# A change to a kernel

A Trainium2 kernel in raw Bass. Each change is traced through the code before it is run; then its result is given, and at the end why.

## The inputs

From the reference program:

~~~python
D_MODEL = 1024
BATCH = 1
SEQ = 256
DEPTH = 2
N_MIXERS = 2
N_RWKV_LAYERS = (DEPTH + 1) // 2
N_GMLP_LAYERS = DEPTH // 2
N_MEM = 256
RWKV_HEAD = 64
RWKV_HEADS = D_MODEL // RWKV_HEAD
LORA_DECAY = 64
LORA_AAA = 64
LORA_GATE = 160
GN_EPS = 64e-5
GMLP_CHUNK = 128
GMLP_WIDTH = 2 * D_MODEL
GMLP_GROUP_DIM = 128
GMLP_GROUPS = GMLP_WIDTH // GMLP_GROUP_DIM
XATTN_HEADS = 4
XATTN_HEAD_DIM = D_MODEL // XATTN_HEADS
D_FF = 2816
RMS_EPS = 1e-6
N_A_LAYERS = DEPTH // 2
N_B_LAYERS = DEPTH - N_A_LAYERS
A_HEADS = 8
A_KEY_DIM = 128
A_VAL_DIM = D_MODEL // A_HEADS
A_FORGET_DIM = A_HEADS * A_KEY_DIM
A_VAL_WIDTH = A_HEADS * A_VAL_DIM
A_IN_WIDTH = 2 * A_FORGET_DIM + 2 * A_VAL_WIDTH
A_CHUNK = 64
B_WINDOWS = (128, 512, 2048)
B_DILATIONS = (1, 4, 16)
B_GROUPS = 3
B_HEADS = 16
B_HEAD_DIM = D_MODEL // B_HEADS
B_QKV_WIDTH = B_GROUPS * B_HEADS * B_HEAD_DIM
B_BLOCK = 128
NUM_BUCKETS = 32
MAX_DISTANCE = 2048
EPS = 1e-6
_drawn_inputs = setup_inputs
def setup_inputs(seed=0):
    out = dict(first_inputs(seed))
    for name, value in second_inputs(seed + 1).items():
        if name != "x":
            out[name + "_2"] = value
    return out
def setup_inputs(seed=0):
    import zlib
    import numpy as np
    out = dict(_drawn_inputs(seed))
    spreads = {}
    factors = {'mem_norm': 4.624,
     'xattn_norm': 7.285,
     'rwkv_w1': 3.633,
     'rwkv_w2': 3.595,
     'rwkv_k_k': 2.846,
     'rwkv_ln_b': 6.795,
     'gmlp_v_norm': 5.664,
     'k_gain_2': 4.108,
     'b_q_gain_2': 3.857}
    for name, (base, spread) in spreads.items():
        noise = np.random.default_rng([zlib.crc32(name.encode()), seed]).standard_normal(out[name].shape)
        drawn = base * np.exp(spread * noise) if base else spread * noise
        out[name] = __import__('jax').numpy.asarray(drawn.astype(out[name].dtype))
    for name, factor in factors.items():
        out[name] = (out[name] * factor).astype(out[name].dtype)
    return out
~~~

## The kernel

This version passes the check below. Parts that the changes do not touch are left out, as marked.

~~~python
from contextlib import ExitStack
import math
import numpy as np
import concourse.bass as bass
from concourse import mybir
F32 = mybir.dt.float32
F32R = mybir.dt.float32r
I32 = mybir.dt.int32
ALU = mybir.AluOpType
ACT = mybir.ActivationFunctionType
AX = mybir.AxisListType
P = 128
T = 256
D = 1024
NC = D // P
F = 2816
FC = F // P
RING = 4
# ... lines 19 to 25 left out
    def done(self, ins, label):
        ins.then_inc(self.sem, 1)
        self.n += 1
        self.counts[label] = self.n
    def wait(self, eng, label):
        eng.wait_ge(self.sem, self.counts.get(label, 1))
# ... lines 32 to 38 left out
    at, out = 0, {}
# ... lines 40 to 54 left out
HEAD = 64
GROUPS = 3
# ... lines 57 to 95 left out
    st = []
# ... lines 97 to 122 left out
    base, row = 0, {8: 0, WIDE: 0}
    for s in out:
        s.base, s.row = base, row[s.width]
# ... lines 126 to 162 left out
        self.hi = sb("hi", [P, RING, WIDE * P], F32R)
        self.lo = sb("lo", [P, RING, WIDE * P], F32R)
# ... lines 165 to 173 left out
        self.base = -(-nc.sbuf_base // 64) * 64
# ... lines 175 to 195 left out
        self.bank = [ctx.enter_context(nc.psum_tensor(f"bank{b}", [P, 512], F32)) for b in range(8)]
# ... lines 197 to 200 left out
        self.slab_used = sem("slab_used")
        self.banks_freed = sem("banks_freed")
        self.h_hi, self.h_lo = sem("h_hi_ready"), sem("h_lo_ready")
        self.kv_hi, self.kv_lo = sem("kv_hi_ready"), sem("kv_lo_ready")
# ... lines 205 to 224 left out
        self.act_done = Steps(sem("mixer_activations"), counts.setdefault("mixer_activations", {}))
# ... lines 226 to 228 left out
    def at(self, name, offset, shape, dt=F32):
# ... lines 230 to 239 left out
class Shared:
# ... lines 241 to 294 left out
    def pe_slab(self, pe, s, bank, moving, ready=None, chunks=range(NC), first=True, whole=True, spare=3, parted=False):
        k, q = self.k, s % RING
        pe.wait_ge(k.lo_ready, s + 1)
        pe.wait_ge(k.banks_freed, RING + s + 1 - spare)
        out = bank[:, :T]
        for kc in chunks:
            if ready:
                ready(kc)
            xh, xl = moving(kc)
            wh, wl = (w[:, q, kc * P:(kc + 1) * P] for w in (k.hi, k.lo))
            last = kc == NC - 1
            pe.matmul(out, wh, xh, start=first and kc == 0, stop=False)
            if parted and kc == 3:
                self.pe_parted(pe, out, wh, xl)
            else:
                pe.matmul(out, wh, xl, start=False, stop=False)
            mm = pe.matmul(out, wl, xh, start=False, stop=last)
        if whole:
            mm.then_inc(k.slab_used, 1)
    def pe_keep_awake(self, pe, n, weights, moving=None):
# ... lines 315 to 325 left out
    def act_stage(self, act, st, follow=None, between=None, split_first=False):
# ... lines 327 to 335 left out
    def pe_stage(self, pe, st, moving, ready, between=None, after_first=None, rest=False, chunks_first=False, pair=False, entry=False):
        k = self.k
        def first_pair(middle):
            for chunks in (range(st.width - 1), range(st.width - 1, st.width)):
                if chunks.start and middle:
                    middle()
                for q in range(2):
# ... lines 343 to 346 left out
                    for kc in chunks:
                        ready(0, kc)
                        xh, xl = moving(0, kc)
                        wh, wl = (w[:, q, kc * P:(kc + 1) * P] for w in (k.hi, k.lo))
# ... lines 351 to 353 left out
                    if last:
                        mm.then_inc(k.slab_used, 1)
        def body(i, skip=0, parted=False):
            for q in range(skip, RING):
                s, kg = st.base + RING * i + q, q % st.per_tile
                pe.wait_ge(k.lo_ready, s + 1)
                if kg == 0:
                    pe.wait_ge(k.banks_freed, s + 1)
                out = k.bank[q - kg][:, :T]
                for kc in range(st.width):
                    if q < st.per_tile:
                        ready(kg, kc)
                    xh, xl = moving(kg, kc)
                    wh, wl = (w[:, q, kc * P:(kc + 1) * P] for w in (k.hi, k.lo))
# ... lines 368 to 374 left out
                mm.then_inc(k.slab_used, 1)
        def by_chunks():
            for kc in range(st.width):
                ready(0, kc)
                for q in range(RING):
                    if kc == 0:
                        pe.wait_ge(k.lo_ready, st.base + q + 1)
                        pe.wait_ge(k.banks_freed, st.base + q + 1)
                    xh, xl = moving(0, kc)
                    wh, wl = (w[:, q, kc * P:(kc + 1) * P] for w in (k.hi, k.lo))
# ... lines 385 to 387 left out
                    if kc == st.width - 1:
                        mm.then_inc(k.slab_used, 1)
# ... lines 390 to 429 left out
    def pe_first_stage(self, pe, st, pair=False, norm=None):
# ... lines 431 to 435 left out
        self.pe_stage_h(pe, st, entry=True)
    def pe_stage_h(self, pe, st, after_first=None, rest=False, pair=False, entry=False):
        k, n = self.k, self.split_n["pe"] - NC
        self.pe_stage(pe, st, lambda kg, kc: (k.Hh[:, kc, :], k.Hl[:, kc, :]),
                      lambda kg, kc: pe.wait_ge(k.h_lo, n + kc + 1), after_first=after_first, rest=rest, pair=pair, entry=entry)
    def dve_project(self, dve, st, dest, scaled=True, before=None, between=None):
# ... lines 442 to 444 left out
        def body(i, ahead):
            for q in range(RING):
                s = st.base + RING * i + q
                dve.wait_ge(k.slab_used, s + 1)
# ... lines 449 to 454 left out
                ins.then_inc(k.banks_freed, 1)
                self.dve_lo(dve, s + RING, q, ahead)
        run(dve, st, body, between)
    def prep(self, eng, e, src, gain, c, split=True, square=True, wait=None):
        k, twice = self.k, gain == "final_norm"
        ns, nq = self.split_n[e] + c, self.square_n[e] + c
        scale = k.both_gains[:, c:c + 1] if twice else k.v1(gain, c)
        if e == "act":
            if wait:
                wait(c)
            if split:
                if twice:
                    eng.wait_ge(k.both_ready, 2)
                eng.activation(k.Hh[:, c, :], src[:, c, :], ACT.Copy, scale=scale).then_inc(k.h_hi, 1)
# ... lines 469 to 472 left out
            if twice:
                if c >= 2:
                    eng.wait_ge(k.fsq_added, c - 1)
                eng.activation(k.FSQ[:, c % 2, :], src[:, c, :], ACT.Square, scale=k.v1(gain, c)).then_inc(k.fsq_ready, 1)
        else:
            if split:
                eng.wait_ge(k.h_hi, ns + 1)
                eng.scalar_tensor_tensor(k.Hl[:, c, :], src[:, c, :], scale,
                                         k.Hh[:, c, :].bitcast(F32), ALU.mult, ALU.subtract).then_inc(k.h_lo, 1)
# ... lines 482 to 510 left out
    def act_resid(self, act, st, gain, keys=False):
        k, split = self.k, gain not in UNSPLIT
        for c in range(NC):
# ... lines 514 to 518 left out
            if gain:
                self.prep(act, "act", k.X, gain, c, split,
                          wait=lambda _: act.wait_ge(k.banks_freed, RING + s + st.per_tile))
# ... lines 522 to 530 left out
    def dve_resid(self, dve, st, coef, gain, keys=False):
        k, split = self.k, gain not in UNSPLIT
        late = st.per_tile == 1
        def prepare(c):
            dve.wait_ge(k.banks_freed, RING + st.base + (c + 1) * st.per_tile)
            self.prep(dve, "dve", k.X, gain, c, split)
        for c in range(NC):
            s = st.base + c * st.per_tile
            dve.wait_ge(k.slab_used, s + st.per_tile)
            dve.scalar_tensor_tensor(k.X[:, c, :], k.bank[s % RING][:, :T], coef, k.X[:, c, :],
                                     ALU.mult, ALU.add).then_inc(k.banks_freed, st.per_tile)
# ... lines 542 to 552 left out
    def norm(self, eng, e, then=None):
# ... lines 554 to 560 left out
        elif e == "act":
# ... lines 562 to 564 left out
            eng.activation(k.STD[:], k.bank[4][:, :T], ACT.Sqrt, bias=k.col(C_EPS), scale=1.0 / D).then_inc(k.std_ready, 1)
# ... lines 566 to 571 left out
    def norm_twice(self, eng, e, then=None):
# ... lines 573 to 579 left out
        elif e == "act":
            eng.wait_ge(k.ss_ready, n + 1)
            eng.wait_ge(k.rstd_ready, n)
            eng.activation(k.STD[:], k.bank[4][:, :T], ACT.Sqrt, bias=k.both_gains[:, NC:NC + 1], scale=1.0 / D).then_inc(k.std_ready, 1)
            eng.activation(k.FSTD[:], k.bank[4][:, T:], ACT.Sqrt, bias=k.col(C_EPS), scale=1.0 / D).then_inc(k.fstd_ready, 1)
# ... lines 585 to 598 left out
    def norm_exp(self, eng, e):
        k, n = self.k, self.norm_n[e]
        if e == "act":
            eng.wait_ge(k.ss_ready, n + 1)
            eng.activation(k.STD[:], k.bank[4][:, :T], ACT.Ln, bias=k.col(C_EPS), scale=1.0 / D).then_inc(k.std_ready, 1)
            eng.wait_ge(k.std_ready, n + 1)
            eng.activation(k.R[:], k.STD[:], ACT.Exp, scale=-0.5).then_inc(k.rstd_ready, 1)
        self.norm_n[e] += 1
class FeedForward:
    def __init__(self, sh, name, order, nxt, keys_next=False, keys_now=False, normed_twice=False):
        self.sh, self.k, self.n, self.next_gain = sh, sh.k, order, nxt
# ... lines 610 to 614 left out
        sh, k = self.sh, self.k
# ... lines 616 to 621 left out
        done = 2 + FC * self.n
# ... lines 623 to 625 left out
    def act(self, act):
        sh, k, st = self.sh, self.k, self.st_in
# ... lines 628 to 630 left out
        def body(i, ahead, split_before=False):
            for j in range(2):
# ... lines 633 to 642 left out
                act.activation(k.Ah[:, bass.ds(m, 1), :].rearrange("p a t -> p (a t)"), k.act32[:, j, :],
                               ACT.Copy).then_inc(k.ah_ready, 1)
# ... lines 645 to 650 left out
    def dve(self, dve):
        sh, k, st = self.sh, self.k, self.st_in
# ... lines 653 to 661 left out
        def body(i, ahead, split_before=False, entry_banks=False):
            for j in range(2):
# ... lines 664 to 666 left out
                dve.wait_ge(k.slab_used, s + 1)
# ... lines 668 to 671 left out
                dve.wait_ge(k.slab_used, s + 2)
                dve.wait_ge(k.a_ready, g + 1)
                dve.tensor_tensor(k.up[:, j, :], up_bank[:, :T], k.R[:], ALU.mult).then_inc(k.banks_freed, 2)
                dve.wait_ge(k.silu_done, g + 3)
                dve.wait_ge(k.banks_freed, RING + s + 2)
# ... lines 677 to 694 left out
class Memory:
    def __init__(self, sh):
        self.sh, self.k, self.st = sh, sh.k, sh.stage["mem_kv"]
        k = sh.k
        self.M = k.at("mem_x", 88 * KB, [P, NC, T])
        self.VT = k.at("mem_vt", k.A0 + 8 * KB, [P, NC, T])
    def pe_half(self, pe, i):
        sh, k, n = self.sh, self.k, self.sh.split_n["pe"]
        s, half = i // 2, i % 2
        sh.pe_slab(pe, self.st.base + s, k.bank[s], lambda kc: (k.Hh[:, kc, :], k.Hl[:, kc, :]),
                   (lambda kc: pe.wait_ge(k.h_lo, n + kc + 1)) if s == 0 else None, chunks=range(4 * half, 4 * half + 4),
                   first=half == 0, whole=half == 1, spare=RING)
    def pe_rest(self, pe):
        sh = self.sh
        sh.split_n["pe"] += NC
        sh.pe_stage_h(pe, self.st, rest=True)
    def pe_values(self, pe):
        k = self.k
        for b in range(4):
            pe.wait_ge(k.banks_freed, RING + self.st.base + NC + 2 * b + 2)
# ... lines 715 to 729 left out
        st = self.st
        self.sh.act_hi(act, st.base + s + RING, s % RING, st.width if s + RING < st.slabs else st.ahead, (st.base + s) // RING + 1)
    def dve_slab(self, dve, s):
        sh, k, st = self.sh, self.k, self.st
        at, q = st.base + s, s % RING
# ... lines 735 to 737 left out
        dve.wait_ge(k.slab_used, at + 1)
        dve.tensor_tensor(out, k.bank[q][:, :T], k.R[:], ALU.mult).then_inc(k.banks_freed, 1)
        sh.dve_lo(dve, at + RING, q, st.width if s + RING < st.slabs else st.ahead)
    def act_values(self, act):
        k = self.k
        for b in range(4):
            k.pe_done.wait(act, f"mem.vt{b}")
            src = k.bank[4 + b][:].rearrange("p (c h j) -> p c h j", c=2, h=2)
            dst = k.memv[:, :, 2 * b * P:(2 * b + 2) * P].rearrange("p h (c j) -> p c h j", c=2)
            k.act_done.done(act.activation(dst, src, ACT.Copy), f"mem.v{b}")
class CrossAttention:
    HEADS, DH = 4, 256
    def __init__(self, sh, name, nxt):
        self.sh, self.k, self.name, self.next_gain = sh, sh.k, name, nxt
# ... lines 752 to 759 left out
        self.st = k.at(n + "st", a + 32 * KB, [P, 4, 4, 2])
    def pe(self, pe):
        sh, k, n = self.sh, self.k, self.name
        sh.pe_first_stage(pe, self.sq)
        def scores(h):
            pe.wait_ge(k.banks_freed, RING + self.sq.base + 2 * h + 2)
# ... lines 766 to 805 left out
        sh, k, n = self.sh, self.k, self.name
# ... lines 807 to 830 left out
        sh, k, n = self.sh, self.k, self.name
# ... lines 832 to 858 left out
class GatedMlp:
    G = 16
    def __init__(self, sh, name, nxt):
        self.sh, self.k, self.next_gain = sh, sh.k, nxt
# ... lines 863 to 867 left out
        self.VT = k.at("gVT", a + 32 * KB, [P, 2 * self.G, P])
# ... lines 869 to 878 left out
    def pe(self, pe):
        sh, k, G = self.sh, self.k, self.G
        sh.pe_first_stage(pe, self.uv, pair=True)
        def slab(s):
            sh.pe_slab(pe, self.uv.base + s, k.bank[s % RING], lambda kc: (k.Hh[:, kc, :], k.Hl[:, kc, :]), spare=RING, parted=s == 2)
# ... lines 884 to 887 left out
        def turn(b):
            k.dve_done.wait(pe, f"g.vn{2 * b + 1}")
            if b >= 2:
                k.act_done.wait(pe, f"g.vt{b - 2}")
# ... lines 892 to 895 left out
        def mix(b):
            k.act_done.wait(pe, f"g.vt{b}")
# ... lines 898 to 920 left out
    def act(self, act):
        sh, k, st, G = self.sh, self.k, self.uv, self.G
# ... lines 923 to 928 left out
        def gelu(s):
            act.wait_ge(k.banks_freed, RING + st.base + s + 1)
# ... lines 931 to 941 left out
        def turned(b):
            k.pe_done.wait(act, f"g.vt{b}")
# ... lines 944 to 966 left out
    def dve(self, dve):
        sh, k, st, G = self.sh, self.k, self.uv, self.G
        sh.norm(dve, "dve")
        dve.wait_ge(k.rstd_ready, sh.norm_n["dve"])
        def slab(s):
            dve.wait_ge(k.slab_used, st.base + s + 1)
            dve.wait_ge(k.gelu_done, s + 1)
            dve.tensor_tensor(self.TMP[:, s % RING, :], k.bank[s % RING][:, :T], k.R[:], ALU.mult).then_inc(k.banks_freed, 1)
            sh.dve_lo(dve, st.base + s + RING, s % RING, 8)
# ... lines 976 to 983 left out
        def scale(g):
# ... lines 985 to 1028 left out
class Hgrn2:
    H = 8
    def __init__(self, sh, name, nxt):
        self.sh, self.k, self.next_gain = sh, sh.k, nxt
# ... lines 1033 to 1036 left out
        self.VT = k.at("hVT", a + 40 * KB, [P, 2, D])
# ... lines 1038 to 1065 left out
    def pe(self, pe):
        sh, k, H = self.sh, self.k, self.H
# ... lines 1068 to 1071 left out
        def gram(n):
# ... lines 1073 to 1086 left out
            for b in range(self.quarters(n)):
                if n == 0:
                    k.act_done.wait(pe, f"h.vt{b}")
                elif n == 1:
                    k.dve_done.wait(pe, f"h.take0.{b}")
                elif n == 2:
                    pe.wait_ge(k.banks_freed, RING + g + NC)
# ... lines 1094 to 1099 left out
        def turn_values():
            pe.wait_ge(k.banks_freed, RING + g)
# ... lines 1102 to 1138 left out
    def act(self, act):
        sh, k, H = self.sh, self.k, self.H
# ... lines 1141 to 1145 left out
        st = sh.stage["hgrn_q"]
        def silu(i, q):
            act.wait_ge(k.banks_freed, RING + st.base + RING * i + q + 1)
# ... lines 1149 to 1170 left out
        sh.act_stage(act, st, silu, split_first=True)
        sh.act_stage(act, sh.stage["hgrn_f"])
        act.wait_ge(k.banks_freed, RING + sh.stage["hgrn_f"].base + NC)
# ... lines 1174 to 1187 left out
        for j in range(NC):
            split("g", j)
            if j == 1:
                for b in range(4):
                    k.pe_done.wait(act, f"h.vt{b}")
# ... lines 1193 to 1198 left out
        act.wait_ge(k.banks_freed, RING + sh.stage["hgrn_g"].base + NC)
# ... lines 1200 to 1219 left out
    def dve(self, dve):
        sh, k, H, C = self.sh, self.k, self.H, self.C
# ... lines 1222 to 1271 left out
        def slab(x, dst, j):
            s = sh.stage[f"hgrn_{x}"].base + j
            dve.wait_ge(k.slab_used, s + 1)
            dve.tensor_tensor(dst[:, j, :], k.bank[s % RING][:, :T], k.R[:], ALU.mult).then_inc(k.banks_freed, 1)
            sh.dve_lo(dve, s + RING, s % RING, 8)
# ... lines 1277 to 1337 left out
class Dilated:
    FIRST, ORDER = (tuple((x, g) for x in order for g in range(GROUPS)) for order in ("kqv", "qkv"))
    def __init__(self, sh, name, nxt):
        self.sh, self.k, self.next_gain = sh, sh.k, nxt
        k, a = sh.k, sh.k.A0
        nc = k.nc
        self.base = sh.stage["dil_k0"].base
# ... lines 1345 to 1350 left out
        self.VT = k.at("dVT", a + 24 * KB, [P, 2, GROUPS, P])
        self.S = k.at("dS", a + 27 * KB, [P, 2, 9, P])
        self.st = k.at("dst", a + 37 * KB, [P, 4, 2, 2])
# ... lines 1354 to 1356 left out
        self.RC = k.at("dRC", a + 39 * KB, [P, 2, 2])
        self.B = [k.at(f"dB{z}", (86 + 6 * z) * KB, [P, 2, GROUPS, T]) for z in range(2)]
        self.BT = k.at("dBT", 98 * KB, [BUCKETS + GROUPS, REACH])
        self.BL = k.at("dBL", 99 * KB + 512, [BUCKETS + GROUPS, 48])
# ... lines 1361 to 1366 left out
        k.loads_before += 32
    def order(self, c):
        return self.ORDER if c else self.FIRST
# ... lines 1370 to 1381 stand in the diff
            return k.bank[4 + e][:, g * T:(g + 1) * T] if g < 2 else k.bank[(6, 3)[e]][:, :T]
        return k.bank[4 + e][:, g * P:(g + 1) * P]
# ... lines 1384 to 1390 stand in the diff
        sh, k = self.sh, self.k
        for c in range(NC):
            for x, g in self.order(c):
                s = self.slab(c, x, g)
                sp.wait_ge(k.lo_ready, s - (RING - 1))
                sh.sp_slab(sp, s % RING, sh.stage[f"dil_{x}{g}"].row + c)
    def pe(self, pe):
        sh, k = self.sh, self.k
        n = sh.split_n["pe"]
        sh.split_n["pe"] += NC
        for c in range(NC):
            for i, (x, g) in enumerate(self.order(c)):
# ... lines 1403 to 1414 stand in the diff
                if c == 0 and i == 1:
                    sh.norm(pe, "pe")
# ... lines 1417 to 1420 left out
                if i - (2 if c else 4) in range(GROUPS):
# ... lines 1422 to 1436 left out
                    self.pe_scores(pe, c, 1)
        moving = lambda kc: (self.Oh[:, kc, :], self.Ol[:, kc, :])
# ... lines 1439 to 1448 stand in the diff
        self.pe_transposes(pe, last, 1)
        for m in range(1, 4):
            sh.pe_slab(pe, s + m, k.bank[m], moving, chunks=late, first=False, whole=False, spare=RING)
# ... lines 1452 to 1454 left out
        for m in range(4):
            sh.pe_slab(pe, s + m, k.bank[m], moving, ready, chunks=range(last - 1, last), first=False, whole=False, spare=RING)
        for m in range(4):
            sh.pe_slab(pe, s + m, k.bank[m], moving, ready, chunks=range(last, NC), first=False, spare=RING)
        for m in range(4, NC):
            sh.pe_slab(pe, s + m, k.bank[m % RING], moving, spare=RING)
    def pe_key_sums(self, pe, c):
# ... lines 1462 to 1464 left out
            k.act_done.wait(pe, f"d.pt{c - 1}.1")
        for g in range(GROUPS):
# ... lines 1467 to 1490 stand in the diff
        k.act_done.wait(pe, f"d.qsq{c}.{g}")
        if g == 0 and c >= 2:
            k.dve_done.wait(pe, f"d.ol{c - 2}")
        for half in range(2):
            at = 2 * (GROUPS * half + g)
# ... lines 1496 to 1516 left out
    def pe_transposes(self, pe, c, half):
# ... lines 1518 to 1523 left out
        for n, (b, j) in enumerate(places):
            ins = pe.transpose(k.bank[b][:, j * P:(j + 1) * P], self.S[:, n // per_head, 3 * half + n % per_head, :], k.ident)
# ... lines 1526 to 1532 stand in the diff
        n = GROUPS * (half + 1)
        for j in range(n):
            g, key_half = (j // 2, j % 2) if half else (j, 0)
            for e in range(2):
                f = slice(e * HEAD, (e + 1) * HEAD)
                ins = pe.matmul(k.bank[7][f, half * P:(half + 1) * P], self.VT[:, key_half, g, f],
                                self.PT[:, self.block(half, e, j), :], start=j == 0, stop=j == n - 1, skip_group_check=True)
        k.pe_done.done(ins, f"d.o{c}.{half}")
    def act(self, act):
        sh, k = self.sh, self.k
        d = lambda ins, label: k.act_done.done(ins, label)
        act.dma_start(self.BT[:], k.io["bias_table"]).then_inc(k.mixer_loads, 16)
        act.dma_start(self.BL[:], k.io["bias_rows"]).then_inc(k.mixer_loads, 16)
# ... lines 1546 to 1553 stand in the diff
                    d(act.activation(self.BR[:], k.bank[7][:48, :REACH], ACT.Copy), "d.bias")
                    k.act_done.wait(act, "d.bias")
                    act.dma_start(self.bias, self.BR[:]).then_inc(k.mixer_stores, 16)
# ... lines 1557 to 1559 left out
                    d(act.activation(self.RR[:], k.R[:, ::-1], ACT.Copy), "d.rr")
# ... lines 1561 to 1575 left out
                if c == 0 and i == 6:
                    k.pe_done.wait(act, "d.rc")
                    d(act.activation(self.RC[:].rearrange("p h n -> p (h n)"), k.bank[7][:, 12:16], ACT.Copy), "d.rc")
# ... lines 1579 to 1581 left out
                if c and i == 5:
                    self.act_probabilities(act, c - 1, 0)
                if i == (6 if c else 3):
# ... lines 1585 to 1590 stand in the diff
        self.act_probabilities(act, last, 1)
        self.act_probabilities(act, last, 0)
        self.act_heads(act, last)
        sh.act_resid(act, self.so, self.next_gain)
    def act_load(self, act, c):
# ... lines 1596 to 1598 left out
        for e in range(2):
            src = bass.AP(self.bias.tensor, (2 * c + e) * REACH, [[1, P], [16 * REACH, GROUPS], [1, T]])
            act.dma_start(self.B[c % 2][:, e], src).then_inc(k.pair_loaded[c % 2], 16)
    def act_squares(self, act, c, g):
        k = self.k
        act.wait_ge(k.banks_freed, RING + self.slab(c, "q", g) + 1)
# ... lines 1605 to 1607 left out
    def act_key_scales(self, act, c):
# ... lines 1609 to 1611 left out
        k.act_done.done(act.activation(self.RK[:, :2, :].rearrange("p g t -> p (g t)"), k.bank[5][:], ACT.Ln, bias=eps,
                                       scale=1.0 / HEAD), f"d.lk{c}")
        k.act_done.done(act.activation(self.RK[:, 2, :], k.bank[6][:, :T], ACT.Ln, bias=eps, scale=1.0 / HEAD), f"d.lk{c}")
        k.act_done.wait(act, f"d.lk{c}")
        k.act_done.done(act.activation(self.RK[:], self.RK[:], ACT.Exp, scale=-0.5), f"d.rk{c}")
    def act_query_scales(self, act, c):
        k = self.k
        k.pe_done.wait(act, f"d.qs{c}.{GROUPS - 1}")
        r = self.RQ[:, c % 2].rearrange("p h g e -> p (h g e)")
# ... lines 1621 to 1639 stand in the diff
        for e in range(2):
            s = self.S[:, e, 3 * half:3 + 6 * half, :]
            k.act_done.done(act.activation(s, s, ACT.Exp, bias=self.st[:, 1, half, e:e + 1],
                                           accum_out=self.st[:, 2, half, e:e + 1]), f"d.exp{c}.{half}")
    def act_probabilities(self, act, c, half):
        k, at = self.k, self.block(half, 0, 0)
        k.pe_done.wait(act, f"d.t{c}.{half}")
        for b, n in self.turned_banks(c, half):
            k.act_done.done(act.activation(self.PT[:, at:at + n, :], k.bank[b][:, :n * P].rearrange("p (a t) -> p a t", a=n),
                                           ACT.Copy), f"d.pt{c}.{half}")
# ... lines 1650 to 1654 left out
    def act_heads(self, act, c):
        k = self.k
        k.pe_done.wait(act, f"d.o{c}.0")
        k.act_done.done(act.activation(self.out(self.Oh, c), self.turned(), ACT.Copy), f"d.oh{c}")
    def dve(self, dve):
        sh, k = self.sh, self.k
        d = lambda ins, label: k.dve_done.done(ins, label)
        kg, qg = (k.vec[:, COL[n]:COL[n] + GROUPS] for n in ("k_gain", "q_gain"))
        d(dve.scalar_tensor_tensor(self.GG[:], kg, HEAD ** -0.5, qg, ALU.mult, ALU.mult), "d.gg")
        for c in range(NC):
            z = c % 2
            for i, (x, g) in enumerate(self.order(c)):
                s = self.slab(c, x, g)
# ... lines 1668 to 1673 stand in the diff
                        ins = dve.tensor_tensor(self.K[z][:, g, :], bank, k.RKV[:], ALU.mult)
                    else:
                        ins = dve.tensor_tensor(self.Q[z][:, g, :], bank[:, ::-1], self.RR[:], ALU.mult)
                    ins.then_inc(k.banks_freed, 1)
                    if g == GROUPS - 1:
                        dve.wait_ge(k.banks_freed, RING + s + 1)
# ... lines 1680 to 1741 left out
class Rwkv7:
# ... lines 1743 to 1748 left out
        self.sh, self.k, self.next_gain = sh, sh.k, nxt
        k = sh.k
        self.st = {x: sh.stage[f"rwkv_{x}"] for x in "rkvo"}
# ... lines 1752 to 1785 left out
        self.D = [k.at(f"rD{z}", (s + 16 * z + 8) * KB, [P, 4, CHUNK]) for z in range(2)]
        self.DT = [k.at(f"rDT{z}", (s + 16 * z + 9) * KB, [P, 4, CHUNK]) for z in range(2)]
        self.AX = [k.at(f"rAX{z}", (s + 16 * z + 10) * KB, [P, 2, 4, HEAD]) for z in range(2)]
        self.VT = [k.at(f"rVT{z}", (s + 16 * z + 12) * KB, [P, 2, P]) for z in range(2)]
# ... lines 1790 to 1807 left out
    def pe(self, pe):
        sh, k, st = self.sh, self.k, self.st
# ... lines 1810 to 1812 left out
        def project(x, between=None):
            hi, lo = self.split[x]
            sh.pe_stage(pe, st[x], lambda kg, kc: (hi[:, kc, :], lo[:, kc, :]),
                        lambda kg, kc: k.dve_done.wait(pe, f"r.rlo{kc}" if x == "r" else f"r.{x}lo"), between,
# ... lines 1817 to 1822 left out
        for c in range(NC):
            for i, (w, src) in enumerate(((self.W1, self.XW), (self.A1, self.XA))):
                ins = pe.matmul(k.bank[5][i * 64:(i + 1) * 64, :T], w[:, c, :], src[:, c, :], start=c == 0, stop=c == NC - 1,
                                skip_group_check=True)
        k.pe_done.done(ins, "r.l1wa")
        k.dve_done.wait(pe, "r.xg1")
        for x, bank, cols in (("g", 7, slice(0, P)), ("h", 4, slice(P, 2 * P))):
# ... lines 1830 to 1846 left out
        for j in range(2):
            for pair in range(4):
# ... lines 1849 to 1851 left out
                pe.matmul(k.bank[4 + pair][:, j * T:(j + 1) * T], self.G2[:, f], self.LG[:, 0, :], start=True, stop=False,
                          skip_group_check=True)
            for pair in range(4):
                r = slice(pair * self.TAIL, (pair + 1) * self.TAIL)
                ins = pe.matmul(k.bank[4 + pair][:, j * T:(j + 1) * T], self.G2T[r, j, :], self.LG[r, 1, :], start=False, stop=True,
                                skip_group_check=True)
# ... lines 1858 to 1860 left out
        hi, lo = self.split["k"]
# ... lines 1862 to 1895 left out
    def pe_values(self, pe, n):
        k, sh, base = self.k, self.sh, self.st["v"].base
        hi, lo = self.split["v"]
        def part(s, half):
# ... lines 1900 to 1912 left out
            chunks = range(NC) if half is None else range(4 * half, 4 * half + 4)
# ... lines 1914 to 1921 left out
        k, sh, c = self.k, self.sh, NC - 1
# ... lines 1923 to 1970 left out
    def pe_before(self, pe, c):
        k, z, AR = self.k, c % 2, self.ar(c)
        def l():
# ... lines 1974 to 1976 left out
            elif c:
                k.dve_done.wait(pe, "r.max2")
                k.dve_done.wait(pe, "r.g2b0")
                pe.wait_ge(k.banks_freed, RING + self.st["v"].base + 5)
# ... lines 1981 to 1995 left out
        def g1():
            if c == 0:
                pe.wait_ge(k.banks_freed, RING + self.st["v"].base)
            elif c == 1:
                pe.wait_ge(k.banks_freed, RING + self.st["v"].base + 6)
# ... lines 2001 to 2007 left out
        def t1():
            if c >= 2:
                k.dve_done.wait(pe, f"r.ys{c - 2}")
            elif c:
                k.act_done.wait(pe, "r.t10")
                pe.wait_ge(k.banks_freed, RING + self.st["v"].base + 8)
            else:
                pe.wait_ge(k.banks_freed, RING + self.st["v"].base + 1)
# ... lines 2016 to 2019 left out
        def t2():
            if c >= 2:
                k.dve_done.wait(pe, f"r.ht{c - 2}")
            elif c:
                k.act_done.wait(pe, "r.t20")
                pe.wait_ge(k.banks_freed, RING + self.st["v"].base + 7)
# ... lines 2026 to 2042 left out
    def pe_invert(self, pe, c):
        k, z = self.k, c % 2
        D, DT, LN = self.D[z], self.DT[z], self.LN[z]
        steps = {}
        units = [(en, hf, i) for en in range(2) for hf in range(2) for i in range(2)]
        for lv in range(1, self.LEVELS + 1):
            def product(out, left, right):
                return pe.matmul(out, left, right, start=True, stop=True, skip_group_check=True)
            def e(lv=lv):
                if lv == 1:
                    if c == 0:
                        pe.wait_ge(k.banks_freed, RING + self.st["v"].base + 3)
# ... lines 2055 to 2078 left out
    def pe_after(self, pe, c):
        k, z, AR = self.k, c % 2, self.ar(c)
        AX, VT, BKT, LN, MQ = self.AX[z], self.VT[z], self.BKT[z], self.LN[z], self.MQ[z]
# ... lines 2082 to 2158 left out
        def y():
# ... lines 2160 to 2165 left out
            for hf in range(2):
                for e in range(2):
                    out = k.bank[7][e * 64:(e + 1) * 64, hf * P:(hf + 1) * P]
                    pe.matmul(out, AX[:, 1, 2 * hf + e, :], LN[:, hf, e, 1, :], start=True, stop=False, skip_group_check=True)
                    ins = pe.matmul(out, VT[:, hf, e * 64:(e + 1) * 64], MQ[:, hf, e, 1, :], start=False, stop=True,
                                    skip_group_check=True)
            k.pe_done.done(ins, f"r.y{c}")
        return {"x1": x1, "w": w, "gt": gt, "u": u_, "z1": lambda: zj(1), "z2": lambda: zj(2), "ys": ys, "ht": ht, "y": y}
    def act(self, act):
        sh, k, st = self.sh, self.k, self.st
# ... lines 2176 to 2215 left out
        for s in range(NC):
            self.act_high(act, "k", s)
            if s == 1:
                act.wait_ge(k.banks_freed, RING + st["k"].base + 1)
# ... lines 2220 to 2245 left out
        base = self.st[x].base
# ... lines 2247 to 2267 left out
        after, before, pre, post = 0 <= a < NC, 0 <= b < NC, p < NC, 0 <= o < NC
# ... lines 2269 to 2339 left out
    def dve(self, dve):
        sh, k, st = self.sh, self.k, self.st
# ... lines 2342 to 2365 left out
        def low(x, src):
            for half in range(2):
                sl = slice(4 * half, 4 * half + 4)
                k.act_done.wait(dve, f"r.{x}hi{half}")
# ... lines 2370 to 2447 left out
    def dve_slab(self, dve, x, s):
        k = self.k
        dve.wait_ge(k.slab_used, self.st[x].base + s + 1)
        bank, out = (s % RING, self.K) if x == "k" else (self.VALUE_BANKS[s], self.V)
        dve.tensor_copy(out[:, s, :], k.bank[bank][:, :T]).then_inc(k.banks_freed, 1)
# ... lines 2453 to 2572 left out
        sh, k, st = self.sh, self.k, self.st
# ... lines 2574 to 2589 left out
    def pool_round(self, pool, n):
# ... lines 2591 to 2595 left out
        def chunks(t):
# ... lines 2597 to 2654 left out
def program(nc, io, blocks, counts):
    with ExitStack() as ctx:
        k = Resources(nc, ctx, io, counts)
        sh = Shared(k, blocks)
# ... lines 2659 to 2661 left out
        sh.memory = memory
# ... lines 2663 to 2665 left out
        def _(sp):
# ... lines 2667 to 2682 left out
            sp.wait_ge(k.banks_freed, RING + sh.n_slabs)
# ... lines 2684 to 2713 left out
        def _(dve):
            dve.sem_inc(k.banks_freed, RING)
            dve.sem_inc(k.silu_done, 2)
            dve.sem_inc(k.a_ready, 2)
            dve.sem_inc(k.al_ready, 2)
            dve.sem_inc(k.gelu_done, RING)
# ... lines 2720 to 2737 left out
def by_feature(a):
    return np.ascontiguousarray(a.reshape(T, -1, P).transpose(2, 1, 0))
def column(a):
    return a.reshape(-1, P).T
def slabs(w, group, tiles=None):
    k, n = w.shape
    s = w.reshape(k // (P * group), group, P, n // P, P).transpose(3, 0, 2, 1, 4)
# ... lines 2745 to 2753 stand in the diff
         "w0": a["rwkv_w0"][0], "a0": a["rwkv_a0"][0], "k_k": a["rwkv_k_k"][0], "k_a": a["rwkv_k_a"][0],
         "r_k": a["rwkv_r_k"][0].reshape(-1), "ln_w": a["rwkv_ln_w"][0], "ln_b": a["rwkv_ln_b"][0],
         "lb0": a["a_lb_logits_2"][0], "lb1": a["a_lb_logits_2"][1], "v_norm": a["gmlp_v_norm"][0],
         "a_out_gain": a["a_out_gain_2"][0], "k_gain": np.tile(a["k_gain_2"], (1, 2)).reshape(-1),
         "q_gain": np.tile(a["b_q_gain_2"][0], (1, 2)).reshape(-1)}
# ... lines 2759 to 2775 left out
         "gmlp_o": a["gmlp_w_o"][0], "hgrn_o": a["a_w_out_2"][0],
         "dil_o": a["b_w_o_2"][0]}
# ... lines 2778 to 2783 stand in the diff
        w[f"hgrn_{x}"] = hg[:, j * D:(j + 1) * D]
    for layer in range(2):
# ... lines 2786 to 2789 left out
    gate_up = np.arange(2 * FC).reshape(2, FC).T.reshape(-1)
    w8, w11 = [], []
    for st in plan(blocks)[0]:
        if st.name.startswith("ffn_in"):
# ... lines 2794 to 2801 stand in the diff
    extra_layout(out, a)
    return {n: np.ascontiguousarray(x) for n, x in out.items()}
def extra_layout(out, a):
    out["ws"] = a["gmlp_w_s"][0].transpose(2, 0, 1)
    out["bs"] = a["gmlp_b_s"][0].reshape(-1)
# ... lines 2807 to 2830 left out
~~~

## The check

Each version is built for the chip and then run in the instruction-level simulator with its race detector on. The run must end, and the outputs must be finite and agree with the reference within bounds. A version can fail by a data race, a semaphore race, a deadlock, NaN or inf, wrong values, a read of memory that it has not written, or a refusal by the build. The simulator fills memory that was never written with NaN and refuses most reads of bytes that still belong to an earlier tile.

## Change 1, to the kernel above

~~~diff
--- before.py
+++ after.py
@@ -1370,12 +1370,7 @@
     def slab(self, c, x, g):
         return self.base + 9 * c + self.order(c).index((x, g))
     def bank(self, s):
-        c, i = divmod(s - self.base, 9)
-        return self.k.bank[(8 * c + i) % 3]
-    def value_banks(self, c):
-        return [self.k.bank[(8 * c + 6 + half) % 3][:, :GROUPS * P] for half in range(2)]
-    def spare(self, c, i):
-        return 4 if c and i < 2 else 3
+        return self.k.bank[(s - self.base) % 3]
     def score_bank(self, half, e, g):
         k = self.k
         if half:
@@ -1384,7 +1379,7 @@
     def turned_banks(self, c, half):
         if half:
             return (4, 4), (5, 4), (6, 4)
-        return ((3, 3), (4, 3)) if c < NC - 1 else ((4, 3), (5, 3))
+        return ((3, 4), (4, 2)) if c < NC - 1 else ((4, 4), (5, 2))
     def block(self, half, e, j):
         return (6 * e if half else 12 + 3 * e) + j
     def sp(self, sp):
@@ -1403,12 +1398,12 @@
                 s = self.slab(c, x, g)
                 if x == "q":
                     sh.pe_slab(pe, s, self.bank(s), lambda kc: (k.Hh[:, kc, :], k.Hl[:, kc, :]),
-                               (lambda kc: pe.wait_ge(k.h_lo, n + kc + 1)) if c == g == 0 else None, spare=self.spare(c, i))
+                               (lambda kc: pe.wait_ge(k.h_lo, n + kc + 1)) if c == g == 0 else None)
                 elif x == "v":
-                    self.pe_value_slab(pe, c, s, g)
+                    self.pe_value_slab(pe, s)
                 else:
                     sh.pe_slab(pe, s, self.bank(s), lambda kc: (k.Kh[:, kc, :], k.Kl[:, kc, :]),
-                               (lambda kc: pe.wait_ge(k.kv_lo, kc + 1)) if c == i == 0 else None, spare=self.spare(c, i))
+                               (lambda kc: pe.wait_ge(k.kv_lo, kc + 1)) if c == i == 0 else None)
                 if c == 0 and i == 0:
                     pe.wait_ge(k.mixer_loads, self.loads)
                     k.pe_done.done(pe.matmul(k.bank[7][:48, :REACH], self.BL[:], self.BT[:], start=True, stop=True), "d.bias")
@@ -1439,10 +1434,10 @@
         ready = lambda kc: k.dve_done.wait(pe, f"d.ol{kc}")
         s, last = self.so.base, NC - 1
         early, late = range(last - 2), range(last - 2, last - 1)
-        sh.pe_slab(pe, s + 1, k.bank[1], moving, ready, chunks=early, whole=False, spare=5)
+        sh.pe_slab(pe, s, k.bank[0], moving, ready, chunks=early, whole=False)
         self.pe_scores(pe, last, 0)
-        sh.pe_slab(pe, s + 2, k.bank[2], moving, chunks=early, whole=False, spare=5)
-        sh.pe_slab(pe, s, k.bank[0], moving, chunks=early, whole=False, spare=1)
+        for m in range(1, 3):
+            sh.pe_slab(pe, s + m, k.bank[m], moving, chunks=early, whole=False)
         k.dve_done.wait(pe, f"d.add{last}.1")
         sh.pe_slab(pe, s + 3, k.bank[3], moving, chunks=early, whole=False, spare=RING)
         sh.pe_slab(pe, s, k.bank[0], moving, ready, chunks=late, first=False, whole=False)
@@ -1467,24 +1462,18 @@
             out = k.bank[5][:, g * T:(g + 1) * T] if g < 2 else k.bank[6][:, :T]
             ins = pe.matmul(out, k.head_ones, self.KSQ[:, g, :], start=True, stop=True)
         k.pe_done.done(ins, f"d.ks{c}")
-    def pe_value_slab(self, pe, c, s, n):
+    def pe_value_slab(self, pe, s):
         k, q = self.k, s % RING
-        banks = self.value_banks(c)
         pe.wait_ge(k.lo_ready, s + 1)
-        if n == 0:
-            pe.wait_ge(k.banks_freed, RING + s - 1)
-        at = 0
-        while at < NC:
-            kc, g = divmod(NC * n + at, GROUPS)
-            m = min(GROUPS - g, NC - at)
-            wh, wl = (w[:, q, at * P:(at + m) * P] for w in (k.hi, k.lo))
+        pe.wait_ge(k.banks_freed, RING + s - 2)
+        for kc in range(NC):
+            wh, wl = (w[:, q, kc * P:(kc + 1) * P] for w in (k.hi, k.lo))
             for half in range(2):
-                out = banks[half][:, g * P:(g + m) * P]
+                out = self.bank(s)[:, half * P:(half + 1) * P]
                 xh, xl = (x[:, kc, half * P:(half + 1) * P] for x in (k.Kh, k.Kl))
-                pe.matmul(out, xh, wh, start=kc == 0, stop=False, skip_group_check=True)
+                pe.matmul(out, xh, wh, start=kc == half == 0, stop=False, skip_group_check=True)
                 pe.matmul(out, xh, wl, start=False, stop=False, skip_group_check=True)
                 ins = pe.matmul(out, xl, wh, start=False, stop=kc == NC - 1, skip_group_check=True)
-            at += m
         ins.then_inc(k.slab_used, 1)
     def pe_query_sums(self, pe, c, g):
         k = self.k
@@ -1526,7 +1515,7 @@
         k.pe_done.done(ins, f"d.t{c}.{half}")
     def pe_output(self, pe, c, half):
         k = self.k
-        k.act_done.wait(pe, f"d.vt{c}")
+        k.act_done.wait(pe, f"d.vt{c}.2")
         k.act_done.wait(pe, f"d.pt{c}.{half}")
         if c < NC - 1:
             k.act_done.wait(pe, f"d.lq{c + 1}")
@@ -1546,8 +1535,6 @@
         for c in range(NC):
             for i, (x, g) in enumerate(self.order(c)):
                 s = self.slab(c, x, g)
-                if i == 8:
-                    self.act_values(act, c)
                 sh.act_hi(act, s + RING, s % RING, 8, s // RING + 1)
                 if c == 0 and i == 1:
                     k.pe_done.wait(act, "d.bias")
@@ -1585,6 +1572,11 @@
                     self.act_key_scales(act, c)
                 if c and i == 7:
                     self.act_heads(act, c - 1)
+                if i == 7:
+                    self.act_values(act, c, 0)
+                    self.act_values(act, c, 1)
+                if i == 8:
+                    self.act_values(act, c, 2)
         last = NC - 1
         self.act_exp(act, last, 1)
         self.act_exp(act, last, 0)
@@ -1621,19 +1613,20 @@
         k.act_done.done(act.activation(r, k.bank[7][:, :12], ACT.Ln, bias=k.col(C_EPS), scale=1.0 / HEAD), f"d.lq{c}")
         k.act_done.wait(act, f"d.lq{c}")
         k.act_done.done(act.activation(r, r, ACT.Exp, scale=-0.5), f"d.rq{c}")
-    def act_values(self, act, c):
-        k, n = self.k, self.base + 9 * c
-        act.wait_ge(k.slab_used, n + 9)
-        act.wait_ge(k.banks_freed, RING + n + 6)
+    def act_values(self, act, c, g):
+        k, s = self.k, self.slab(c, "v", g)
+        act.wait_ge(k.slab_used, s + 1)
+        act.wait_ge(k.banks_freed, RING + s)
         if c:
             k.pe_done.wait(act, f"d.o{c - 1}.0")
         else:
             k.act_done.wait(act, "d.rc")
-        for half, bank in enumerate(self.value_banks(c)):
-            ins = act.activation(self.VT[:, half].rearrange("p g f -> p (g f)"), bank, ACT.Copy, scale=self.RC[:, half, 0:1])
-            k.act_done.done(ins, f"d.vt{c}")
-        k.act_done.wait(act, f"d.vt{c}")
-        act.sem_inc(k.banks_freed, 3)
+        for half in range(2):
+            ins = act.activation(self.VT[:, half, g, :], self.bank(s)[:, half * P:(half + 1) * P], ACT.Copy,
+                                 scale=self.RC[:, half, 0:1])
+            k.act_done.done(ins, f"d.vt{c}.{g}")
+        k.act_done.wait(act, f"d.vt{c}.{g}")
+        act.sem_inc(k.banks_freed, 1)
     def act_exp(self, act, c, half):
         k = self.k
         k.dve_done.wait(act, f"d.nmax{c}.{half}")
@@ -1668,6 +1661,8 @@
                 if c == 0 and x == "q" and g == 0:
                     k.act_done.wait(dve, "d.rr")
                 if x != "v":
+                    if c and i == 0:
+                        dve.wait_ge(k.banks_freed, RING + s)
                     dve.wait_ge(k.slab_used, s + 1)
                     bank = self.bank(s)[:, :T]
                     if x == "k":
@@ -2745,9 +2740,6 @@
     if tiles is not None:
         s = s[tiles]
     return s.reshape(-1, P, group * P)
-def value_slabs(w, n):
-    w = w.reshape(NC, P, GROUPS, NC, P).transpose(3, 0, 2, 1, 4).reshape(NC, GROUPS, NC, P, P)
-    return w[:, n].transpose(0, 2, 1, 3).reshape(NC, P, NC * P)
 def lay_out(a, blocks):
     a = {n: np.asarray(v) for n, v in a.items()}
     v = {"mem_norm": a["mem_norm"], "final_norm": a["final_norm"], "kv_norm": a["kv_norm_2"],
@@ -2778,6 +2770,7 @@
     for g in range(GROUPS):
         w[f"dil_q{g}"] = a["b_w_q_2"][0][:, g * D:(g + 1) * D]
         w[f"dil_k{g}"] = a["w_kv_2"][:, g * D:(g + 1) * D]
+        w[f"dil_v{g}"] = a["w_kv_2"][:, (GROUPS + g) * D:(GROUPS + g + 1) * D]
     for j, x in enumerate("rkv"):
         w[f"rwkv_{x}"] = rkv[:, j * D:(j + 1) * D]
     for j, x in enumerate("qfig"):
@@ -2794,8 +2787,6 @@
             w8.append(slabs(ffn[int(st.name[-1])][0], 8, gate_up))
         elif st.name.startswith("ffn_out"):
             w11.append(slabs(ffn[int(st.name[-1])][1], WIDE))
-        elif st.name.startswith("dil_v"):
-            w8.append(value_slabs(a["w_kv_2"][:, GROUPS * D:], int(st.name[-1])))
         else:
             w8.append(slabs(w[st.name], 8))
     out["w8"], out["w11"] = np.concatenate(w8), np.concatenate(w11)
~~~

### Trace

1. The hunks, in order.
- `bank(s)` becomes `(s - base) % 3`; `value_banks` and `spare` go. PSUM banks 0 to 2.
- `turned_banks` for half 0 splits 6 blocks as 4+2 instead of 3+3. Banks 3/4 (4/5 for the last c), `PT`.
- `pe`: q and k slabs take the default `spare=3`; `pe_value_slab(pe, s)`. Semaphore `banks_freed`.
- Output projection: early slabs in order m = 0, 1, 2, `spare=3`.
- `pe_value_slab`: one bank per group, two halves in columns 0:128 and 128:256, `start=kc == half == 0`.
- `pe_output` waits `d.vt{c}.2`.
- `act`: `act_values` moves from the head of i == 8 to the end of i == 7 (g = 0, 1) and of i == 8 (g = 2).
- `act_values`: per group, writes `VT[:, half, g, :]`, adds 1 to `banks_freed`.
- `dve`: new wait `banks_freed >= RING + s` at c > 0, i == 0.
- Host: `value_slabs` goes; `dil_v{g}` goes through `slabs(w, 8)`.

2. Bank rotation. With n = base + 9c, slab n+i uses bank i % 3, since 9 is a multiple of 3. `banks_freed` starts at RING, so RING + s + 1 means slabs up to s are freed, provided increments come in slab order. `pe_slab` waits `RING + s + 1 - spare` = RING + s − 2, which is slab s − 3 freed, the previous user of that bank. `pe_value_slab` waits the same `RING + s - 2`. For c = 1, i = 0: s = base+9, bank 0, needs slab base+6 (v0 of c = 0, bank 0) freed. For c = 7, i = 8: s = base+71, bank 2, needs base+68 (k2, bank 2). The counts match the banks.

3. Is the increment order fixed with two incrementers? DVE increments for i = 0..5, ACT for i = 6..8. ACT g = 0 waits `RING + s` = RING+n+6, which needs DVE's sixth increment, then adds one. g = 1 waits RING+n+7 and g = 2 waits RING+n+8, both met by ACT's own earlier `sem_inc`. PE can start q0 of c+1 at RING+n+7, so DVE could increment before ACT's g = 1 and g = 2. The new DVE line waits RING+n+9 at i == 0 and holds DVE until all three have come. So `act_squares`' wait `RING + slab + 1` and DVE's `RING + s + 1` keep a single meaning. Each `sem_inc` follows `k.act_done.wait(act, f"d.vt{c}.{g}")`, whose count is that of the second copy, so it comes after completion.

4. PSUM flags in `pe_value_slab`. At kc = 0, half 0, the first matmul has start and clears the bank's bits on all four quadrants. At kc = 0, half 1, `start=False` meets clear bits in columns 128:256. The Trainium skill, PSUM — Partial Sum Buffer, states that such a matmul overwrites, and names "first flag only on the first matmul, disjoint columns" as a working idiom. kc = 1..7 accumulate in both halves. Stale q/k data in those columns is overwritten, not added. Each output is 128 partitions × 128 fp32, inside one bank.

5. Layout. `slabs(w, 8)` on [1024, 1024] gives [tile, p, kc·128 + col], so slab c, chunk kc is W[kc·128+p, c·128+col]. As moving operand against stationary `Kh[:, kc, half]` this gives V[token, feature] of group g, tile c. Columns (3+g)·D match the old `w_kv_2[:, GROUPS*D:]` with g as the major index. Slab count and width are unchanged. `VT[:, half, g, :]` is [128, 128], matches the bank slice, and is what `pe_output` reads as `VT[:, key_half, g, f]`. Values agree.

6. `VT` hazards. The write waits `d.o{c-1}.0`; as in the old code this treats half 0 as the last reader (the order of `pe_output` calls is left out, and `act_heads` relies on the same label). The read waits `d.vt{c}.2`, the highest of ACT's counts for the three groups, and that label is recorded for every c at i == 8. The `RC` scale is covered by `d.rc`, written at c == 0, i == 6, ahead of i == 7.

7. Can the moved `act_values` deadlock? ACT at the end of i == 7 has issued `act_hi` up to slab n+11. g = 0 needs `slab_used >= n+7`, RING+n+6 and `d.o{c-1}.0`. `act_heads(c-1)` just above already waits `d.o{c-1}.0`, so that adds nothing. g = 1 needs `slab_used >= n+8`, meaning v1 is done. The `act_hi` at i == 8 refills slot (n+8) % 4, which PE must have finished with slab n+8; `act_hi` at i == 7 likewise concerns slab n+7. So v1 is needed at that place already, if `act_hi` waits as its slot reuse requires; its body is left out. PE's v1 needs `lo_ready` n+8, whose hi came at i == 3, and RING+n+5 from DVE. Neither depends on later ACT work.

8. The new PE and DVE dependencies across c. PE q0 of c+1 needs ACT g = 0 (old: RING+n+6), and q1 needs g = 1 (old: RING+n+7, met only after all three). q2 needs RING+n+9 in both versions. ACT g = 0 and 1 depend on PE slabs n+6, n+7 and on work that ACT finished before i == 7, all earlier on PE than q0 of c+1. DVE at i == 0 of c+1 waits for g = 2, which needs `act_hi` at i == 8 and v2 done. v2 needs `lo_ready` n+9 and RING+n+6, both from DVE's trip c. The lo of slab n+13 comes after the wait and is needed only at i = 4 of c+1. PE extras placed after i = 6 and 7 (lines 1422 to 1436) are left out; they had to finish before the old `act_values`, which sat one `act_hi` later with DVE unable to be past i == 8's needs. No cycle shows in the printed lines.

9. Output projection. Let s = so.base = n+9 for c = 7. Slab s on bank 0 waits RING+s−2 (v0 freed), s+1 on bank 1 waits v1, and s+2 on bank 2 waits RING+s (v2). All match step 2. `pe_scores(last, 0)` uses banks 4 and 5, outside these. The `ready` waits for `d.ol0..4` now sit on the first slab issued, m = 0, so later slabs inherit them. The late call on bank 0 repeats a met wait. `dve_resid` increments after `slab_used >= s+1`, which follows slab s+2's wait on RING+s, so it is ordered after ACT's last increment.

10. `turned_banks`. Half 0 blocks are 12+3e+j, indices 12..17, six in a row. Bank 3 with 4 blocks is 512 fp32, exactly one bank; bank 4 takes 2. `act_probabilities` reads `n` from the list, and `pe_transposes` walks `places` with `n // per_head`. The building of `places` and the advance of `at` are left out. Bank 3 columns 384:512 are newly written. Its other user in the loop over c, `score_bank` (1, 1, 2), takes columns 0:256 of the same bank and had to be ordered at bank level already. The 4-block form is the one half 1 uses.

11. Entry at c = 0. `spare(0, i)` was 3 and `(8·0+i) % 3` equals i % 3, so the first six slabs behave as before. v0..v2 now use banks 0, 1, 2, with bank 2 guarded by RING+n+6 (q2 freed).

12. Weighing. No printed line yields a certain fault. The riskiest new access is DVE's increment for q0 of c+1 against ACT's increments for v1 and v2, closed by `dve.wait_ge(k.banks_freed, RING + s)`. Next is the half-1 matmul without start, closed by the bit-clearing rule in step 4. A deadlock through the left-out PE extras is possible but unshown. The forecast is a pass.

Verdict before the run: it passes the check (chance of passing: 80 in 100).

### Result

The version passed the check. It also gave the right result on a Trainium2 chip.

## Why change 1 passed

A near version failed with a semaphore race:

~~~text
SemaphoreRace: DVE (I-10102) increments semaphore 107:banks_freed from 601 to 602 and is not ordered after PE (I-24430)'s wait for it >= 601, which can be met by Activation (I-5182) (incremented it to 601) and also by this update: on hardware the wait may pass after either.
~~~

From that version to this one:

~~~diff
--- before.py
+++ after.py
@@ -1472,5 +1472,5 @@
                 out = self.bank(s)[:, half * P:(half + 1) * P]
                 xh, xl = (x[:, kc, half * P:(half + 1) * P] for x in (k.Kh, k.Kl))
-                pe.matmul(out, xh, wh, start=kc == 0, stop=False, skip_group_check=True)
+                pe.matmul(out, xh, wh, start=kc == half == 0, stop=False, skip_group_check=True)
                 pe.matmul(out, xh, wl, start=False, stop=False, skip_group_check=True)
                 ins = pe.matmul(out, xl, wh, start=False, stop=kc == NC - 1, skip_group_check=True)
@@ -1662,4 +1662,6 @@
                     k.act_done.wait(dve, "d.rr")
                 if x != "v":
+                    if c and i == 0:
+                        dve.wait_ge(k.banks_freed, RING + s)
                     dve.wait_ge(k.slab_used, s + 1)
                     bank = self.bank(s)[:, :T]
~~~

The weak place is `banks_freed`, which two engines increment. DVE adds one per q or k slab, and ACT now adds one per value group. With increments of one each, a wait on a count covers a particular slab only while no increment that the wait does not count can come before one that it counts. This rule follows from the code, and the message enforces it.

With n = base + 9c, PE starts slab n+9 at RING+n+7, after ACT's g = 0. DVE could then increment before ACT's g = 2. It could pass g = 1 too only if nothing else holds it: g = 1 stands ahead of `act_hi` at i == 8, whose result DVE's `dve_lo` for slab n+12 presumably needs (both bodies are left out). The new line `dve.wait_ge(k.banks_freed, RING + s)` asks for RING+n+9 and holds DVE until all three have landed. The earlier kernel needed no such line. There the single `act.sem_inc(k.banks_freed, 3)` stood ahead of `act_hi` at i == 8, so DVE reached trip c+1 after it, if `dve_lo` waits for that hi half (its body is left out). The counts alone did not suffice: with `spare` 4 the wait at i = 1 asked RING+n+7 on bank (8c + 9) % 3, which held half 0's values.

The near version lacks this wait. PE (I-24430) waits for 601, which Activation (I-5182) or DVE (I-10102) can meet. The wait is likely slab n+11's, at RING+n+9: ACT's step to 601 is then g = 2, and DVE's step to 602 is slab n+9's. If DVE's increment met it in place of g = 2, PE would overwrite bank 2 before v2 was copied out (not run on a chip).

That version also had `start=kc == 0`. By the Trainium skill, PSUM — Partial Sum Buffer, the second start clears half 0's bits and loses its kc = 0 sum. No run shows this, because the race was reported first.

The trace in hindsight. Step 3 decided it. It found that "DVE could increment before ACT's g = 1 and g = 2" and closed the gap with the new DVE wait at RING+n+9, the line the near version lacks. Step 4 closed the other line that differs, the start flag.

Step 8 is false in one point: the old `act_values` did not sit "one `act_hi` later". It stood ahead of `act_hi` at i == 8, the same place relative to `act_hi` as the new g = 0 and g = 1, and one `act_hi` earlier than g = 2. Moving g = 2 behind that `act_hi` is probably what let DVE overtake it. Step 3 probably overstates the gap for g = 1, for the same reason; its conclusion stands.

Steps 6, 7, 8 and 10 rested on left-out lines: the order of the `pe_output` calls, the body of `act_hi`, the PE work after i = 6 and 7, and the building of `places`. Step 8's argument that DVE could not be "past i == 8's needs" was a guess. The pass settles these doubts: no deadlock arose, and the 4+2 split gave right values in the simulator and on the chip.

To carry over. When a change splits one engine's single increment of a counting semaphore into several, and another engine increments the same semaphore, check for each wait value whether an increment of the other engine that the wait does not count can arrive before one that it counts. Find the wait that holds that engine back.
